# Timing of the prefetch and hi/lo split of the first gate-weight block, ahead of the layer-0 partial FFN passes

A Trainium2 kernel in Tile, reviewed for correctness before it was run.

## The reference

~~~python
import jax
import jax.numpy as jnp
from jax import lax
import numpy as np
D_MODEL = 2048
BATCH = 1
SEQ = 256
DEPTH = 2
GRID_W = 64
CTX_LEN = 256
N_MIXERS = 4
NORM_EPS = 1e-6
POOL_WINDOWS = (2, 4, 8, 16)
POOL_GROUP = D_MODEL // len(POOL_WINDOWS)
NA_HEAD_DIM = 64
NA_HEADS = D_MODEL // NA_HEAD_DIM
NA_KH = 8
NA_KW = 16
ROPE_BASE = 10000.0
SG_CHUNK = 128
SG_WIDTH = D_MODEL
SG_GROUPS = 16
RW_HEAD_DIM = 64
RW_HEADS = D_MODEL // RW_HEAD_DIM
RW_DECAY_LORA = max(32, int(round(1.8 * D_MODEL ** 0.5 / 32)) * 32)
RW_ICLR_LORA = max(32, int(round(1.8 * D_MODEL ** 0.5 / 32)) * 32)
RW_GATE_LORA = max(32, int(round(0.6 * D_MODEL ** 0.8 / 32)) * 32)
RW_GN_EPS = 64e-5
D_FF = 5504
kernel_name = "hybrid_pool_natten_gmlp_rwkv7_dit"
def rms_norm(x, g):
    xf = x.astype(jnp.float32)
    y = xf * lax.rsqrt(jnp.mean(xf * xf, axis=-1, keepdims=True) + NORM_EPS)
    return (y * g.astype(jnp.float32)).astype(x.dtype)
def modulate(x, shift, scale):
    return x * (1 + scale) + shift
def conv_ffn(u, w_gate, w_up, conv_w, conv_b, w_down):
    T = u.shape[1]
    gp = jnp.pad(u @ w_gate, ((0, 0), (1, 1), (0, 0)))
    gte = gp[:, :T] * conv_w[0] + gp[:, 1:T + 1] * conv_w[1] + gp[:, 2:] * conv_w[2] + conv_b
    return (jax.nn.silu(gte) * (u @ w_up)) @ w_down
def pool_mix(u, w, b, scale):
    B, T, D = u.shape
    uf = u.astype(jnp.float32)
    t = jnp.arange(T)
    parts = []
    for g, win in enumerate(POOL_WINDOWS):
        left, right = win // 2, win - 1 - win // 2
        ug = uf[..., g * POOL_GROUP:(g + 1) * POOL_GROUP]
        cs = jnp.cumsum(jnp.pad(ug, ((0, 0), (left + 1, right), (0, 0))), axis=1)
        window_sum = cs[:, win:win + T] - cs[:, :T]
        count = (jnp.minimum(t + right, T - 1) - jnp.maximum(t - left, 0) + 1).astype(jnp.float32)
        parts.append(window_sum / count[None, :, None] - ug)
    p = jnp.stack(parts, axis=2).astype(u.dtype)
    y = jnp.einsum('btgc,gcd->btgd', p, w).reshape(B, T, D) + b
    return y * scale
def axial_rope(t):
    T, dh = t.shape[1], t.shape[-1]
    half = dh // 2
    pos = jnp.arange(T)
    inv_freq = ROPE_BASE ** (-jnp.arange(0, half, 2, dtype=jnp.float32) / half)
    def rotate(u, p):
        ang = p.astype(jnp.float32)[:, None] * inv_freq
        cos, sin = jnp.cos(ang)[:, None], jnp.sin(ang)[:, None]
        u1, u2 = jnp.split(u, 2, axis=-1)
        return jnp.concatenate([u1 * cos - u2 * sin, u1 * sin + u2 * cos], axis=-1)
    tf = t.astype(jnp.float32)
    out = jnp.concatenate([rotate(tf[..., :half], pos // GRID_W),
                           rotate(tf[..., half:], pos % GRID_W)], axis=-1)
    return out.astype(t.dtype)
def neighbourhood_attention(a_ctx, a_lat, w_qkv, rpb, w_o, need_ctx_out):
    B, T, D = a_lat.shape
    L = a_ctx.shape[1]
    H, dh = NA_HEADS, NA_HEAD_DIM
    rows = T // GRID_W
    kh, kw = min(NA_KH, rows), NA_KW
    scale = dh ** -0.5
    f32 = jnp.float32
    qkv = (a_lat @ w_qkv).reshape(B, T, 3, H, dh)
    q, k, v = axial_rope(qkv[:, :, 0]), axial_rope(qkv[:, :, 1]), qkv[:, :, 2]
    kvc = (a_ctx @ w_qkv[:, D:]).reshape(B, L, 2, H, dh)
    kc, vc = kvc[:, :, 0], kvc[:, :, 1]
    y_ctx = None
    if need_ctx_out:
        qc = (a_ctx @ w_qkv[:, :D]).reshape(B, L, H, dh)
        s = jnp.einsum('bqhd,bkhd->bhqk', qc, kc, preferred_element_type=f32) * scale
        p = jax.nn.softmax(s, axis=-1).astype(vc.dtype)
        y_ctx = jnp.einsum('bhqk,bkhd->bqhd', p, vc).reshape(B, L, D) @ w_o
    q_rows = q.reshape(B, rows, GRID_W, H, dh).transpose(1, 0, 3, 2, 4)
    to_grid = lambda z: z.reshape(B, rows, GRID_W, H, dh).transpose(0, 3, 1, 2, 4)
    k_grid, v_grid = to_grid(k), to_grid(v)
    col = jnp.arange(GRID_W)
    col_start = jnp.clip(col - kw // 2, 0, GRID_W - kw)
    col_ok = (col[None, :] >= col_start[:, None]) & (col[None, :] < col_start[:, None] + kw)
    band_ok = jnp.tile(col_ok, (1, kh))
    dc = jnp.clip(col[None, :] - col[:, None], -(kw - 1), kw - 1) + NA_KW - 1
    rpb_cols = rpb[:, :, dc]
    n_loc = kh * GRID_W
    def row_block(args):
        r, q_r = args
        rs = jnp.clip(r - kh // 2, 0, rows - kh)
        k_band = lax.dynamic_slice_in_dim(k_grid, rs, kh, axis=2).reshape(B, H, n_loc, dh)
        v_band = lax.dynamic_slice_in_dim(v_grid, rs, kh, axis=2).reshape(B, H, n_loc, dh)
        dr = rs + jnp.arange(kh) - r + NA_KH - 1
        bias = rpb_cols[:, dr].transpose(0, 2, 1, 3).reshape(H, GRID_W, n_loc)
        s_loc = jnp.einsum('bhqd,bhkd->bhqk', q_r, k_band, preferred_element_type=f32) * scale + bias
        s_loc = jnp.where(band_ok, s_loc, -jnp.inf)
        s_ctx = jnp.einsum('bhqd,bkhd->bhqk', q_r, kc, preferred_element_type=f32) * scale
        p = jax.nn.softmax(jnp.concatenate([s_loc, s_ctx], axis=-1), axis=-1).astype(v_band.dtype)
        return (jnp.einsum('bhqk,bhkd->bhqd', p[..., :n_loc], v_band)
                + jnp.einsum('bhqk,bkhd->bhqd', p[..., n_loc:], vc))
    o = lax.map(row_block, (jnp.arange(rows), q_rows))
    y_lat = o.transpose(1, 0, 3, 2, 4).reshape(B, T, D) @ w_o
    return y_ctx, y_lat
def spatial_gating_mix(u, w_in, b_in, norm_g, w_s, b_s, w_o):
    B, T, _ = u.shape
    z = jax.nn.gelu(u @ w_in + b_in)
    zu, zv = jnp.split(z, 2, axis=-1)
    zv = rms_norm(zv, norm_g).reshape(B, T // SG_CHUNK, SG_CHUNK, SG_GROUPS, SG_WIDTH // SG_GROUPS)
    zv = jnp.einsum('gpq,bnqgc->bnpgc', w_s, zv) + b_s.T[:, :, None]
    return (zu * zv.reshape(B, T, SG_WIDTH)) @ w_o
def rwkv7_project(u, mu, w_rkv, w0, w1, w2, a0, a1, a2, g1, g2, k_k, k_a, need_out):
    B, T, D = u.shape
    f32 = jnp.float32
    heads = lambda z: z.reshape(z.shape[:-1] + (RW_HEADS, RW_HEAD_DIM)).astype(f32)
    prev = jnp.pad(u, ((0, 0), (1, 0), (0, 0)))[:, :T] - u
    nxt = jnp.pad(u, ((0, 0), (0, 1), (0, 0)))[:, 1:] - u
    shifted = lambda n: u + prev * mu[0, n] + nxt * mu[1, n]
    xw, xk, xv, xa = shifted(1), shifted(2), shifted(3), shifted(4)
    k = heads(xk @ w_rkv[1])
    v = heads(xv @ w_rkv[2])
    kk = k * heads(k_k)
    kk = kk * lax.rsqrt(jnp.maximum(jnp.sum(kk * kk, axis=-1, keepdims=True), 1e-12))
    ka = heads(k_a)
    decay, key, iclr = [], [], []
    for d in range(2):
        logw = -jax.nn.softplus(-(w0[d] + jnp.tanh(xw @ w1[d]) @ w2[d])) - 0.5
        decay.append(jnp.exp(-jnp.exp(heads(logw))))
        a = jax.nn.sigmoid(heads(a0[d] + (xa @ a1[d]) @ a2[d]))
        iclr.append(a)
        key.append(k * (1.0 + (a - 1.0) * ka))
    r = g = None
    if need_out:
        r = heads(shifted(0) @ w_rkv[0])
        g = jax.nn.sigmoid(shifted(5) @ g1) @ g2
    return dict(r=r, g=g, v=v, kk=kk, k=key, w=decay, a=iclr)
def wkv_scan(state0, w, k, v, kk, a, r, reverse):
    tm = lambda z: jnp.moveaxis(z, 1, 0)
    xs = (tm(w), tm(k), tm(v), tm(kk), tm(a)) + ((tm(r),) if r is not None else ())
    def step(S, inp):
        w_t, k_t, v_t, kk_t, a_t = inp[:5]
        S = (S * w_t[:, :, None, :]
             - jnp.einsum('bhvk,bhk->bhv', S, kk_t)[..., None] * (kk_t * a_t)[:, :, None, :]
             + v_t[..., None] * k_t[:, :, None, :])
        y = jnp.einsum('bhvk,bhk->bhv', S, inp[5]) if len(inp) == 6 else None
        return S, y
    S, ys = lax.scan(step, state0, xs, reverse=reverse)
    return S, (None if r is None else jnp.moveaxis(ys, 0, 1))
def rwkv7_readout(p, ys, r_k, ln_g, ln_b, w_o, dtype):
    f32 = jnp.float32
    hs = (RW_HEADS, RW_HEAD_DIM)
    y = ys[0] + ys[1]
    mean = jnp.mean(y, axis=-1, keepdims=True)
    var = jnp.mean(jnp.square(y - mean), axis=-1, keepdims=True)
    y = (y - mean) * lax.rsqrt(var + RW_GN_EPS)
    y = y * ln_g.reshape(hs).astype(f32) + ln_b.reshape(hs).astype(f32)
    rk = r_k.astype(f32)
    bonus = (jnp.sum(p['r'] * p['k'][0] * rk, axis=-1, keepdims=True)
             + jnp.sum(p['r'] * p['k'][1] * rk, axis=-1, keepdims=True)) * p['v']
    out = (y + bonus).reshape(y.shape[:2] + (-1,)).astype(dtype) * p['g']
    return out @ w_o
def rwkv7_mix(a_ctx, a_lat, mu, w_rkv, w0, w1, w2, a0, a1, a2, g1, g2, k_k, k_a, r_k,
              ln_g, ln_b, w_o, need_ctx_out):
    proj = lambda u, need: rwkv7_project(u, mu, w_rkv, w0, w1, w2, a0, a1, a2, g1, g2, k_k, k_a, need)
    pc, pl = proj(a_ctx, need_ctx_out), proj(a_lat, True)
    B = a_lat.shape[0]
    s0 = jnp.zeros((B, RW_HEADS, RW_HEAD_DIM, RW_HEAD_DIM), jnp.float32)
    yc_dirs, yl_dirs = [], []
    for d in range(2):
        rev = d == 1
        s_ctx, yc = wkv_scan(s0, pc['w'][d], pc['k'][d], pc['v'], pc['kk'], pc['a'][d], pc['r'], rev)
        _, yl = wkv_scan(s_ctx, pl['w'][d], pl['k'][d], pl['v'], pl['kk'], pl['a'][d], pl['r'], rev)
        yc_dirs.append(yc)
        yl_dirs.append(yl)
    y_lat = rwkv7_readout(pl, yl_dirs, r_k, ln_g, ln_b, w_o, a_lat.dtype)
    y_ctx = rwkv7_readout(pc, yc_dirs, r_k, ln_g, ln_b, w_o, a_ctx.dtype) if need_ctx_out else None
    return y_ctx, y_lat
def setup_inputs(seed: int = 0) -> dict:
    key = jax.random.key(seed)
    keys = iter(jax.random.split(key, 64))
    f32 = jnp.float32
    D, F = D_MODEL, D_FF
    nrm = lambda shape, s: jax.random.normal(next(keys), shape, f32) * s
    gain = lambda shape: 1.0 + nrm(shape, 0.02)
    nA, nB, nC, nD = [len(range(m, DEPTH, N_MIXERS)) for m in range(N_MIXERS)]
    inp = {}
    inp['x'] = nrm((BATCH, SEQ, D), 1.0)
    inp['c'] = nrm((BATCH, D), 1.0)
    inp['ctx'] = nrm((BATCH, CTX_LEN, D), 1.0)
    inp['c_ctx'] = nrm((D,), 1.0)
    inp['norm1_g'] = gain((DEPTH, D))
    inp['norm2_g'] = gain((DEPTH, D))
    inp['w_mod'] = nrm((DEPTH, D, 6 * D), 0.5 * D ** -0.5)
    inp['b_mod'] = nrm((DEPTH, 6 * D), 0.02)
    inp['ffn_w_gate'] = nrm((DEPTH, D, F), D ** -0.5)
    inp['ffn_w_up'] = nrm((DEPTH, D, F), D ** -0.5)
    inp['ffn_conv_w'] = nrm((DEPTH, 3, F), 3 ** -0.5)
    inp['ffn_conv_b'] = nrm((DEPTH, F), 0.02)
    inp['ffn_w_down'] = nrm((DEPTH, F, D), F ** -0.5)
    inp['final_norm_g'] = gain((D,))
    inp['pool_w'] = nrm((nA, len(POOL_WINDOWS), POOL_GROUP, POOL_GROUP), POOL_GROUP ** -0.5)
    inp['pool_b'] = nrm((nA, D), 0.02)
    inp['pool_scale'] = gain((nA, D))
    inp['na_w_qkv'] = nrm((nB, D, 3 * D), D ** -0.5)
    inp['na_rpb'] = nrm((nB, NA_HEADS, 2 * NA_KH - 1, 2 * NA_KW - 1), 0.1)
    inp['na_w_o'] = nrm((nB, D, D), D ** -0.5)
    inp['sg_w_in'] = nrm((nC, D, 2 * SG_WIDTH), D ** -0.5)
    inp['sg_b_in'] = nrm((nC, 2 * SG_WIDTH), 0.02)
    inp['sg_norm_g'] = gain((nC, SG_WIDTH))
    inp['sg_w_s'] = nrm((nC, SG_GROUPS, SG_CHUNK, SG_CHUNK), SG_CHUNK ** -0.5)
    inp['sg_b_s'] = gain((nC, SG_GROUPS, SG_CHUNK))
    inp['sg_w_o'] = nrm((nC, SG_WIDTH, D), SG_WIDTH ** -0.5)
    inp['rw_mu'] = jax.random.uniform(next(keys), (nD, 2, 6, D), f32, 0.0, 0.5)
    inp['rw_w_rkv'] = nrm((nD, 3, D, D), D ** -0.5)
    inp['rw_w0'] = jax.random.uniform(next(keys), (nD, 2, D), f32, -6.0, 0.0)
    inp['rw_w1'] = nrm((nD, 2, D, RW_DECAY_LORA), D ** -0.5)
    inp['rw_w2'] = nrm((nD, 2, RW_DECAY_LORA, D), 0.5 * RW_DECAY_LORA ** -0.5)
    inp['rw_a0'] = nrm((nD, 2, D), 0.1)
    inp['rw_a1'] = nrm((nD, 2, D, RW_ICLR_LORA), D ** -0.5)
    inp['rw_a2'] = nrm((nD, 2, RW_ICLR_LORA, D), 0.5 * RW_ICLR_LORA ** -0.5)
    inp['rw_g1'] = nrm((nD, D, RW_GATE_LORA), D ** -0.5)
    inp['rw_g2'] = nrm((nD, RW_GATE_LORA, D), RW_GATE_LORA ** -0.5)
    inp['rw_k_k'] = 0.85 + nrm((nD, D), 0.02)
    inp['rw_k_a'] = gain((nD, D))
    inp['rw_r_k'] = nrm((nD, RW_HEADS, RW_HEAD_DIM), 0.1)
    inp['rw_ln_g'] = gain((nD, D))
    inp['rw_ln_b'] = nrm((nD, D), 0.02)
    inp['rw_w_o'] = nrm((nD, D, D), D ** -0.5)
    return inp
def reference(x, c, ctx, c_ctx, norm1_g, norm2_g, w_mod, b_mod, ffn_w_gate, ffn_w_up, ffn_conv_w,
              ffn_conv_b, ffn_w_down, final_norm_g, pool_w, pool_b, pool_scale, na_w_qkv, na_rpb,
              na_w_o, sg_w_in, sg_b_in, sg_norm_g, sg_w_s, sg_b_s, sg_w_o, rw_mu, rw_w_rkv, rw_w0,
              rw_w1, rw_w2, rw_a0, rw_a1, rw_a2, rw_g1, rw_g2, rw_k_k, rw_k_a, rw_r_k, rw_ln_g,
              rw_ln_b, rw_w_o):
    B, T, D = x.shape
    h, hc = x, ctx
    silu_c, silu_cc = jax.nn.silu(c), jax.nn.silu(c_ctx)
    for i in range(DEPTH):
        m, j = i % N_MIXERS, i // N_MIXERS
        last = i == DEPTH - 1
        ml = (silu_c @ w_mod[i] + b_mod[i]).reshape(B, 6, 1, D)
        mc = (silu_cc @ w_mod[i] + b_mod[i]).reshape(6, 1, 1, D)
        a_lat = modulate(rms_norm(h, norm1_g[i]), ml[:, 0], ml[:, 1])
        ctx_read = (not last) or m in (1, 3)
        a_ctx = modulate(rms_norm(hc, norm1_g[i]), mc[0], mc[1]) if ctx_read else None
        if m == 0:
            y_lat = pool_mix(a_lat, pool_w[j], pool_b[j], pool_scale[j])
            y_ctx = None if last else pool_mix(a_ctx, pool_w[j], pool_b[j], pool_scale[j])
        elif m == 1:
            y_ctx, y_lat = neighbourhood_attention(a_ctx, a_lat, na_w_qkv[j], na_rpb[j], na_w_o[j], not last)
        elif m == 2:
            y_lat = spatial_gating_mix(a_lat, sg_w_in[j], sg_b_in[j], sg_norm_g[j], sg_w_s[j], sg_b_s[j], sg_w_o[j])
            y_ctx = None if last else spatial_gating_mix(a_ctx, sg_w_in[j], sg_b_in[j], sg_norm_g[j],
                                                         sg_w_s[j], sg_b_s[j], sg_w_o[j])
        else:
            y_ctx, y_lat = rwkv7_mix(a_ctx, a_lat, rw_mu[j], rw_w_rkv[j], rw_w0[j], rw_w1[j], rw_w2[j],
                                     rw_a0[j], rw_a1[j], rw_a2[j], rw_g1[j], rw_g2[j], rw_k_k[j],
                                     rw_k_a[j], rw_r_k[j], rw_ln_g[j], rw_ln_b[j], rw_w_o[j], not last)
        h = h + ml[:, 2] * y_lat
        h = h + ml[:, 5] * conv_ffn(modulate(rms_norm(h, norm2_g[i]), ml[:, 3], ml[:, 4]),
                                    ffn_w_gate[i], ffn_w_up[i], ffn_conv_w[i], ffn_conv_b[i], ffn_w_down[i])
        if not last:
            hc = hc + mc[2] * y_ctx
            hc = hc + mc[5] * conv_ffn(modulate(rms_norm(hc, norm2_g[i]), mc[3], mc[4]),
                                       ffn_w_gate[i], ffn_w_up[i], ffn_conv_w[i], ffn_conv_b[i], ffn_w_down[i])
    return rms_norm(h, final_norm_g)
_drawn_inputs = setup_inputs
def setup_inputs(seed=0):
    import zlib
    import numpy as np
    out = dict(_drawn_inputs(seed))
    spreads = {}
    factors = {'norm1_g': 8.0,
     'norm2_g': 6.47,
     'ffn_conv_b': 8.0,
     'final_norm_g': 7.788,
     'pool_b': 8.0,
     'pool_scale': 8.0,
     'na_rpb': 64.0}
    for name, (base, spread) in spreads.items():
        noise = np.random.default_rng([zlib.crc32(name.encode()), seed]).standard_normal(out[name].shape)
        drawn = base * np.exp(spread * noise) if base else spread * noise
        out[name] = jnp.asarray(drawn.astype(out[name].dtype))
    for name, factor in factors.items():
        out[name] = (out[name] * factor).astype(out[name].dtype)
    return out
~~~

## The kernel before

This version passed the check below.

Parts that the change does not touch are left out, as marked.

~~~python
from contextlib import ExitStack
import numpy as np
import concourse.bass as bass
import concourse.tile as tile
from concourse import mybir
from concourse.masks import make_identity
from concourse._compat import with_exitstack
F32 = mybir.dt.float32
F32R = mybir.dt.float32r
AF = mybir.ActivationFunctionType
ALU = mybir.AluOpType
AX = mybir.AxisListType
PSUM = bass.MemoryType.PSUM
P = 128
D = 2048
KT = D // P
T = 256
F = 5504
NF = F // P
H = 32
W = 64
EPS = 1e-6
MASKED = -1.0e30
PAD = 8
POOL_WINDOWS = (2, 4, 8, 16)
NS = 8
NC = 6
LEAD = 18
RATE = 20
PMAX = 30
PACE = 3.5
NRH = 3
GATES = (16, 22)
_VEC = [
# ... lines 35 to 40 left out
_OFF = {}
# ... lines 42 to 45 left out
NVEC = _n
@with_exitstack
def kernel_body(ctx: ExitStack, tc: tile.TileContext, xT, cxT, wmod, wg, wu, wd, wp,
                         wq, wv, wo, vec, cc, rope, inv, strips, out):
    nc = tc.nc
    main = ctx.enter_context(tc.tile_pool(name="main", bufs=1))
    wst = ctx.enter_context(tc.tile_pool(name="wst", bufs=3))
    whp = ctx.enter_context(tc.tile_pool(name="whp", bufs=3))
    ap0 = ctx.enter_context(tc.tile_pool(name="ap0", bufs=1))
    pp = ctx.enter_context(tc.tile_pool(name="pp", bufs=1, space=PSUM))
    nbank = [None]
    def bank(tag, name):
        if tag == "d" and nbank[0] is not None:
            nbank[0] += 1
            if nbank[0] % 4 == 0:
                tag = "m"
        return pp.tile([P, 512], F32, tag=tag, bufs={"gu": 4, "d": 3, "m": 1}[tag], name=name)
    def flat(a):
        return a.rearrange("p s t -> p (s t)")
    vt = main.tile([P, NVEC], F32, name="vt")
# ... lines 66 to 69 left out
    ones = main.tile([P, P], F32, name="ones")
    nc.gpsimd.memset(ones, 1.0)
    minus_half = main.tile([P, 4], F32, name="minus_half")
    nc.gpsimd.memset(minus_half, -0.5)
    ident = main.tile([P, P], F32, name="ident")
    make_identity(nc, ident)
    sc2 = main.tile([P, KT, 2], F32, name="sc2")
    nc.sync.dma_start(sc2, cc)
    nc.scalar.activation(sc2, sc2, AF.Silu)
    hl = main.tile([P, KT, T], F32, name="hl")
# ... lines 80 to 82 left out
    RING = {"wst": 3, "wm": 2, "wa": 1}
    rooms = ["wst"] * 3 + ["wm"] * 2 + ["wa"]
    def lend(ks):
        rooms[:] = [r for r in rooms if r in RING or r in ks] + [k for k in ks if k not in rooms]
    def stage(name):
        r = rooms.pop(0)
        rooms.append(r)
        if r in RING:
            return wst.tile([P, 1024], F32, tag=r, bufs=RING[r], name=name)
        return ap0.tile([P, 1024], F32, tag=f"A{r}", name=name)
    LAST = [None]
# ... lines 94 to 101 left out
    def split(ts, name, share=0):
        parts = []
        for j, (t, n) in enumerate(ts):
            turn[0] += 1
            pools = [whp] * 3 + extra
            pool = pools[turn[0] % len(pools)]
            hi = pool.tile([P, 1024], F32R, tag="wh", name=f"{name}h{j}")
            lo = pool.tile([P, 1024], F32R, tag="wl", name=f"{name}l{j}")
            with ExitStack() as behind:
                for ins in hold:
                    behind.enter_context(tc.issue_after(ins))
                nc.scalar.copy(hi[:, :n], t[:, :n])
                eng = nc.gpsimd if share and turn[0] % share == 0 else nc.vector
                eng.tensor_tensor(lo[:, :n], t[:, :n], hi[:, :n].bitcast(F32), op=ALU.subtract)
            parts.append((hi, lo))
# ... lines 117 to 131 left out
    def mod_pe(chs, sc, pool):
        ps = bank("m", f"mod{chs[0]}")
        for c, ch in enumerate(chs):
            for g in range(4):
                ts = load(lambda a, b: wmod[0, ch, g, :, a:b], 2048, f"wm0_{ch}_{g}")
                for j in range(4):
                    at = 32 * (4 * g + j) + 30 - 2 * c
                    nc.tensor.matmul(ps[32 * j : 32 * j + 32, :], sc[:, at : at + 32],
                                     ts[j // 2][0][:, 512 * (j % 2) : 512 * (j % 2) + 512],
                                     start=(c == 0 and g == 0), stop=(ch == chs[-1] and g == 3),
                                     tile_position=(0, 32 * j))
                if ch == chs[-1] and g == 3:
                    ev = pool.tile([P, 512], F32, tag="t2", name=f"modev{ch}")
# ... lines 145 to 147 left out
        with tc.high_priority() if ch in (0, 4, 8, 16) else ExitStack():
# ... lines 149 to 151 left out
            for c, ch in enumerate(chs):
                r = main.tile([P, 4, 2], F32, name=f"modT0_{ch}")
                nc.vector.tensor_reduce(out=r, in_=by_row(p2, 2 * c), axis=AX.X, op=ALU.add)
                finish_mod(0, ch, r)
    m0 = main.tile([P, 4, 4, 2], F32, name="modT0")
    for q in range(4):
        modT[0, 20 + q] = m0[:, q]
    m1 = main.tile([P, 24, 4, 2], F32, name="modT1")
    for ch in range(24):
        modT[1, ch] = m1[:, ch]
    def mod_pieces(pool):
        sums = pool.tile([P, 32, 16], F32, name="modr")
# ... lines 164 to 166 left out
        def fold(acc, at, name):
            t = f0.tile([P, 512], F32, tag="t2", name=f"modu_{name}")
# ... lines 169 to 173 left out
        def staged(name):
            tags.append(tags.pop(0))
            if tags[-1] == "macc":
                return pool.tile([P, 1024], F32, tag="macc", bufs=1, name=name)
            return wst.tile([P, 1024], F32, tag="wm", bufs=RING["wm"], name=name)
        def sums_of(name):
            return wst.tile([P, 1024], F32, tag="wa", bufs=1, name=name).rearrange("p (s n) -> p s n", s=2)
# ... lines 181 to 262 left out
    class Norm:
        def __init__(self, streams, pool, name, ends=1):
            self.streams, self.pool, self.name, self.ends = streams, pool, name, ends
            self.n = T * len(streams)
            self.acc = None
            self.last = []
        def add(self, h_of, k):
            sq = self.pool.tile([P, 512], F32, tag="t2", name=f"{self.name}q{k}")
            with self.urgent(k):
                for s in self.streams:
                    nc.scalar.activation(sq[:, T * s : T * s + T], h_of(s)[:, k, :], AF.Square)
                if k >= KT - self.ends:
                    self.last.append(sq)
                elif self.acc is None:
                    self.acc = sq
                else:
                    nc.vector.tensor_tensor(self.acc[:, : self.n], self.acc[:, : self.n], sq[:, : self.n], op=ALU.add)
        def urgent(self, k):
            return tc.high_priority() if self.ends > 1 and k >= KT - self.ends - 1 else ExitStack()
        def totals(self):
            nj = self.n // P
            sqs = [self.acc] + self.last
            na = len(sqs)
            ps = bank("d", f"{self.name}s")
            for i, sq in enumerate(sqs):
# ... lines 288 to 290 left out
            v = main.tile([P, 4], F32, name=f"{self.name}v")[:, :nj]
# ... lines 292 to 296 left out
        def spread(self, v, js, pb):
            dg = self.pool.tile([P, 512], F32, tag="t2", name=f"{self.name}d{js[0]}")
            for i, j in enumerate(js):
                nc.vector.tensor_scalar(dg[:, P * i : P * i + P], ident, v[:, j : j + 1], None, op0=ALU.mult)
            n = P * len(js)
            nc.tensor.matmul(pb[:, :n], ones, dg[:, :n], start=True, stop=True)
            return pb
# ... lines 304 to 313 left out
    A = {}
    def normalise(l, which, h_of, streams, rstd, pool, ks=range(KT), keep=A):
        for k in ks:
            a = ap0.tile([P, 2, 2, T], F32R, tag=f"A{k}", name=f"A{k}_{l}_{which}")
            y = pool.tile([P, 2, T], F32, tag="t2", name=f"nrm{l}{which}{k}")
            for s in streams:
# ... lines 320 to 322 left out
                nc.scalar.activation(a[:, 0, s, :], y[:, s], AF.Identity, bias=M(l, which, k, s))
                if l == 0 and k % 2 and k < 12:
                    nc.scalar.activation(y[:, s], y[:, s], AF.Identity, bias=M(l, which, k, s))
                    nc.gpsimd.tensor_tensor(a[:, 1, s, :], y[:, s], a[:, 0, s, :].bitcast(F32), op=ALU.subtract)
# ... lines 327 to 329 left out
            keep[k] = a
            if l == 1 and k == 1:
                hold[:] = [ins.ins]
    chunks = [list(range(f, min(f + 4, NF))) for f in range(0, NF, 4)]
    v_first = []
    with ExitStack() as ph0:
        p0 = ph0.enter_context(tc.tile_pool(name="p0", bufs=1, reuse_waits="tile"))
        f0 = ph0.enter_context(tc.tile_pool(name="f0", bufs=6, reuse_waits="tile"))
        hc = p0.tile([P, KT, T], F32, name="hc")
        away = ph0.enter_context(tc.tile_pool(name="away", bufs=1, space=bass.MemoryType.DRAM))
        home = [away.tile([P, 4, 2, T], F32, name=f"home{g}") for g in range(4)]
        def h_of(s):
            return hc if s else hl
        def act_tile(name, dt):
            return f0.tile([P, 2, 512], dt, tag="act", bufs=7, name=name)
        PART = {}
        wsh = p0.tile([P, 2, NS, 2], F32, name="wsh")
        def late(f):
            res = []
            for q in range(2):
# ... lines 350 to 352 left out
                else:
                    with ExitStack() as now:
                        if f == NC:
                            now.enter_context(tc.high_priority())
                        r = f0.tile([P, 512], F32, tag="t2", name=f"late{f}_{q}")
# ... lines 358 to 363 left out
        def gate0(f, pg, pu):
            g1 = f0.tile([P, 2, T], F32, tag="t2", name=f"g1_{f}")
# ... lines 366 to 371 left out
            sg = f0.tile([P, 512], F32, tag="t2", name=f"sg_{f}")
            nc.scalar.activation(sg, flat(g1), AF.Silu)
            nc.vector.tensor_tensor(sg, sg, pu, op=ALU.mult)
            if f == NS - 1:
                a = mp.tile([P, 2, 512], F32R, tag="macc", bufs=1, name=f"act_{f}")
# ... lines 377 to 384 left out
        HELD = {}
        late_norm = []
        with ExitStack() as phs:
            st = phs.enter_context(tc.tile_pool(name="st", bufs=2, reuse_waits="tile"))
            sc = st.tile([P, 32 * KT + 30], F32, bufs=1, name="sc")
# ... lines 390 to 398 left out
            rs1 = st.tile([P, 512], F32, bufs=1, name="rs1")
            nc.scalar.copy(rs1, pr)
            n2 = Norm(both, p0, "n2")
            n2.acc = p0.tile([P, 512], F32, name="n2acc")
            nc.gpsimd.memset(n2.acc, 0.0)
            n2.pool = f0
            WP = T + 2 * PAD
            pads = []
            for j in range(2):
                t = st.tile([P, 2, WP], F32, bufs=1, name=f"pad{j}")
# ... lines 409 to 411 left out
            for j in range(2):
                t = st.tile([P, 158], F32, bufs=1, name=f"sh{j}")
                nc.gpsimd.memset(t, 0.0)
                shs.append(t)
            READY = set()
# ... lines 417 to 433 left out
            STEPS = (9, 9, 9, 9, 13, 13, 17, 17)
            def windows(pad, win, name):
                src, w = pad, 1
                while w < win:
                    n = WP - 2 * w + 1
                    if w == 1:
                        dst = st.tile([P, 2, WP], F32, tag="ws", name=name)[:, 0 : pad.shape[1]]
# ... lines 441 to 448 left out
            def parts_of(pf, k):
                ph = ap0.tile([P, 2, 2, T], F32R, tag=f"A{k}", name=f"ph{k}")
# ... lines 451 to 460 left out
            def mixer(g):
                win = POOL_WINDOWS[g]
                inv_t = st.tile([P, T], F32, bufs=1, tag="inv", name=f"inv{g}")
                nc.sync.dma_start(inv_t, inv[:, g, :])
                gsc = st.tile([P, 8], F32, bufs=1, name=f"gsc{g}")
                gbi = st.tile([P, 8], F32, bufs=1, name=f"gbi{g}")
                pa = []
                banks = []
                if g == 0:
                    z = ap0.tile([P, 1024], F32, tag="A6", name="z")[:, 0:T]
# ... lines 471 to 476 left out
                    for k in range(4):
                        if k % 2 == 0:
                            room = ap0.tile([P, 2, 2, T], F32, tag=f"A{4 + k // 2}", name=f"pf{k}")
# ... lines 480 to 489 left out
                        for s in both:
                            v = pfs[k][:, s, :]
                            nc.scalar.activation(v, v, AF.Copy, scale=M(0, 1, k, s))
                            nc.vector.scalar_tensor_tensor(v, z, M(0, 0, k, s), v, op0=ALU.mult, op1=ALU.add)
                        pa.append(parts_of(pfs[k], k))
                    yield
                    banks = [bank("gu", f"pm0_{m}") for m in range(4)]
                    for i in range(4):
                        for m in range(4):
                            pool_mm(banks[m], parts, pa, i, m)
                for i in range(4 if g else 0):
                    k = 4 * g + i
                    pad = pads[k % 2]
                    y = f0.tile([P, 2, T], F32, tag="t2", name=f"py{k}")
                    for s in both:
                        nc.vector.scalar_tensor_tensor(y[:, s], h_of(s)[:, k, :], M(0, 1, k, s), rs1[:, T * s : T * s + T],
                                                       op0=ALU.mult, op1=ALU.mult)
                        nc.scalar.activation(pad[:, s, PAD : PAD + T], y[:, s], AF.Identity, bias=M(0, 0, k, s))
                    pf = f0.tile([P, 2, T], F32, tag="t2", name=f"pf{k}")
                    pooled(pf, pad, inv_t, win, f"ws{k}")
                    pa.append(parts_of(pf, k))
                    if i == 3:
                        parts = ld(wp[g], f"wp{g}")
                    yield
                nc.vector.tensor_tensor(gsc, modT[0, 8 + g].rearrange("p i s -> p (i s)"), V("ps")[:, 8 * g : 8 * g + 8],
                                        op=ALU.mult)
                nc.vector.tensor_tensor(gbi, gsc, V("pb")[:, 8 * g : 8 * g + 8], op=ALU.mult)
                for m in range(4):
                    if banks:
                        ps = banks[m]
                    else:
                        ps = bank("d", f"pm{g}_{m}")
                        for i in range(4):
                            pool_mm(ps, parts, pa, i, m)
                    k = 4 * g + m
                    y = f0.tile([P, 2, T], F32, tag="t2", name=f"pz{k}")
                    for s in both:
                        j = 2 * m + s
                        v = ps[:, T * s : T * s + T]
                        if g == 0 and s == 0:
                            nc.vector.tensor_scalar(y[:, s], v, gsc[:, j : j + 1], gbi[:, j : j + 1],
                                                    op0=ALU.mult, op1=ALU.add)
                        else:
                            nc.scalar.activation(y[:, s], v, AF.Identity, scale=gsc[:, j : j + 1], bias=gbi[:, j : j + 1])
                        eng = nc.vector if g == 0 and s == 0 else nc.gpsimd
                        eng.tensor_tensor(h_of(s)[:, k, :], h_of(s)[:, k, :], y[:, s], op=ALU.add)
                    if g:
                        n2.add(h_of, k)
                    if m % 2:
                        yield
                for i in range(4):
                    k = 4 * g + i
                    a = ap0.tile([P, 2, 2, T], F32R, tag=f"A{k}", name=f"Ad{k}")
                    for s in both:
                        nc.scalar.activation(a[:, 0, s, :], h_of(s)[:, k, :], AF.Copy, scale=M(0, 4, k, s))
                        nc.vector.scalar_tensor_tensor(a[:, 1, s, :], h_of(s)[:, k, :], M(0, 4, k, s),
                                                       a[:, 0, s, :].bitcast(F32), op0=ALU.mult, op1=ALU.subtract)
                    A[k] = a
                    if i == 1:
                        yield
                yield
                for m in range(0 if g else 4):
                    n2.add(h_of, m)
                yield
            sums = []
            def early_shifts(g, c, sh, ts):
                pw = bank("d", f"pw{g}_{c}")
                for i in range(4):
                    at = 32 * i + 30 - 2 * c
                    for jj, (t, n) in enumerate(ts):
                        w = t.rearrange("p (f c) -> p f c", c=512)
                        nc.tensor.matmul(pw[32 * i : 32 * i + 32, 256 * jj : 256 * jj + 256], sh[:, at : at + 32],
                                         w[:, :, P * i : P * i + P], start=True, stop=True, tile_position=(0, 32 * i))
                if (g, c) == (0, 0):
                    sums[:] = [act_tile("shsum", F32)[:, 0]]
                    nc.scalar.copy(sums[0], pw)
                    return
                old = sums[0]
                if (g, c) == (3, 0):
                    sums[0] = flat(st.tile([P, 2, WP], F32, tag="ws", name="shlast"))[:, 0:512]
                nc.vector.tensor_tensor(sums[0], old, pw, op=ALU.add)
            def partial(g, sh, between):
                step = 0
                c = 0
                for fa in range(0, NS, 4):
                    for q, (nm, wsrc) in enumerate((("g", wg), ("u", wu))):
                        if step:
                            ahead.clear()
                        if ahead:
                            ts, parts = ahead
                        else:
                            ts = load(lambda a, b: wsrc[0, fa + a // 512 : fa + b // 512, :, 512 * g : 512 * g + 512]
                                      .rearrange("f p c -> p f c"), 2048, f"wc{nm}{g}_{fa}")
                            parts = split(ts, f"wc{nm}{g}_{fa}")
                        for j in range(4):
                            f = fa + j
                            between(2 * step)
                            if j == (3 if fa == 0 and q == 0 else 0):
                                need(20 * g + 21)
                                assert g in READY
                                early_shifts(g, c, sh, ts)
                            if f >= NC:
                                if g == 0:
                                    HELD[f, q] = bank("gu", f"c{nm}_{f}")
                                ps = HELD[f, q]
                                first, final = g == 0, g == 3
                            else:
                                ps = bank("d", f"c{nm}{g}_{f}")
                                first = final = True
                            hi, lo = parts[j // 2]
                            for i in range(4):
                                o = 512 * (j % 2) + P * i
                                xh, xl = flat(A[4 * g + i][:, 0]), flat(A[4 * g + i][:, 1])
                                nc.tensor.matmul(ps, hi[:, o : o + P], xh, start=(first and i == 0), stop=False)
                                nc.tensor.matmul(ps, hi[:, o : o + P], xl, start=False, stop=False)
                                ins = nc.tensor.matmul(ps, lo[:, o : o + P], xh, start=False, stop=(final and i == 3))
                                if i == 1:
                                    between(2 * step + 1)
                            step += 1
                            first_tile.append(ins.ins)
                            if f >= NC:
                                continue
                            if g == 0:
                                if q == 0:
                                    PART[f] = act_tile(f"part{f}", F32)
                                nc.scalar.copy(PART[f][:, q], ps)
                            else:
                                ins = nc.vector.tensor_tensor(PART[f][:, q], PART[f][:, q], ps, op=ALU.add)
                                if g == 3:
                                    added.append(ins.ins)
                        c += 1
                        if g < 3 or q == 0:
                            continue
                        p2 = bank("d", f"pt{fa}")
                        for i in range(4):
                            nc.tensor.transpose(p2[:, P * i : P * i + P], sums[0][:, P * i : P * i + P], ident)
                        for qq in range(2):
                            nc.vector.tensor_reduce(out=wsh[:, qq, fa : fa + 4, :], in_=by_row(p2, fa + 2 * qq), axis=AX.X,
                                                    op=ALU.add)
            lend(range(7, KT))
            ahead = []
            first_tile = []
            first = mix = mixer(0)
            for n in (0, 8, 11, 13, 17, 17, 17):
                need(n)
                if n == 17 and not ahead:
                    ahead.append(load(lambda a, b: wg[0, a // 512 : b // 512, :, 0:512].rearrange("f p c -> p f c"), 2048,
                                      "wcg0_0"))
                elif len(ahead) == 1:
                    ahead.append(split(ahead[0], "wcg0_0"))
                next(mix)
            rstd = None
            BACK = {(2, 31): range(4, 8), (3, 9): range(8, 12), (3, 17): ()}
            for g in range(4):
                lend((range(8, KT), [*range(12, KT), *range(4)], range(8), range(4, 12))[g])
                mix = mixer(g + 1) if g < 3 else None
                todo = [20 * g + 20 + n for n in STEPS] if g < 3 else []
                last = [14]
                F = {}
                rstd = n2.acc
                def between(half):
                    if g or half > 1:
                        with tc.issue_after(first_tile[0]) if (g, half) == (0, 2) else ExitStack():
                            need(min(20 * g + LEAD + RATE * (half + 1) // 32, 20 * g + LEAD + PMAX))
                    if (g, half) == (0, 4):
                        next(first)
                    if (g, half) in BACK:
                        lend(BACK[g, half])
                    if g == 3 and half == NRH:
                        n2.total = n2.totals()
                        n2.power(n2.total)
                    if g == 3 and half == NRH + 1:
                        nc.scalar.copy(rstd, n2.spread(n2.total, range(4), bank("d", "n2b")))
                        late_norm.append(rstd)
                    if todo and done[0] > todo[0] and half >= last[0] + 2:
                        last[0] = half
                        todo.pop(0)
                        next(mix)
                    k = (half - NRH - 1) // 2
                    if g == 3 and 0 <= k < 12 and (half - NRH) % 2:
                        with ExitStack() as behind:
                            for ins in shifted + added[-2:-1]:
                                behind.enter_context(tc.issue_after(ins))
                            normalise(0, 3, h_of, both, rstd, f0, range(k, k + 1), keep=F)
                    e = (half - 14) // 2
                    if g == 3 and half % 2 == 0 and 0 <= e < 8:
                        with tc.issue_after(LAST[0]):
                            nc.sync.dma_start(home[e // 2][:, :, e % 2], h_of(e % 2)[:, 4 * (e // 2) : 4 * (e // 2) + 4, :])
                    if g == 3 and half in GATES:
                        e = GATES.index(half)
                        acts[e], _ = gate0(e, *late(e))
                partial(g, shs[g % 2], between)
                for n in todo:
                    need(n)
                    next(mix)
            need(81)
            nbank[0] = 0
            A.update(F)
        whx = ph0.enter_context(tc.tile_pool(name="whx", bufs=1, reuse_waits="tile"))
        mp = ph0.enter_context(tc.tile_pool(name="mp", bufs=1, reuse_waits="tile"))
        quad = mp.tile([P, 4, 32], F32, name="quad")
        extra.append(whx)
        pieces = mod_pieces(mp)
        owed = [0.0]
        scaled = [False]
        kept = [False]
        unscaled = [3]
        def part():
            cost = next(pieces, 1e9)
            if cost == "scaled":
                scaled[0] = True
            elif cost == "kept":
                kept[0] = unscaled[0] > 0
            else:
                owed[0] -= cost
        def pump():
            rooms[:] = ["wst"] * 3
            owed[0] += PACE
            while owed[0] > 0.0 and not kept[0]:
                part()
        def gu_mm(ps, parts, ks):
            for k in ks:
                hi, lo = parts[k // 8]
                c = P * (k % 8)
                xh, xl = flat(A[k][:, 0]), flat(A[k][:, 1])
                nc.tensor.matmul(ps, hi[:, c : c + P], xh, start=(k == 0), stop=False)
                nc.tensor.matmul(ps, hi[:, c : c + P], xl, start=False, stop=False)
                nc.tensor.matmul(ps, lo[:, c : c + P], xh, start=False, stop=(k == KT - 1))
        def gu0(f):
            res = []
            both_parts = []
            for nm, wsrc in (("g", wg), ("u", wu)):
                parts = ld(wsrc[0, f], f"w{nm}0_{f}")
                if f > NS:
                    pump()
                ps = bank("gu", f"{nm}0_{f}")
                gu_mm(ps, parts, range(12 if f == NS else KT))
                res.append(ps)
                both_parts.append(parts)
            for ps, parts in zip(res, both_parts) if f == NS else ():
                gu_mm(ps, parts, range(12, KT))
            return res
        n3 = Norm(both, f0, "n3", 2)
        def down0(c, fs, acts, after=None):
            n = len(fs)
            last = c == len(chunks) - 1
            while c > 2 and not scaled[0]:
                part()
            for mg in range(4):
                parts = split(load(lambda a, b: wd[0, mg, :, fs[0] + a // 512 : fs[0] + b // 512, :], 512 * n, f"wd0_{c}_{mg}"),
                              f"wd0_{c}_{mg}")
                if c > 0:
                    pump()
                for m in range(4):
                    ps = bank("d", f"d0_{c}_{mg}_{m}")
                    for i in range(n):
                        hi, lo = parts[i // 2]
                        o = 512 * (i % 2) + P * m
                        xh, xl = acts[i]
                        nc.tensor.matmul(ps, hi[:, o : o + P], xh, start=(i == 0), stop=False)
                        nc.tensor.matmul(ps, hi[:, o : o + P], xl, start=False, stop=False)
                        nc.tensor.matmul(ps, lo[:, o : o + P], xh, start=False, stop=(i == n - 1))
                    k = 4 * mg + m
                    if last:
                        with n3.urgent(k):
                            for s in both:
                                nc.vector.scalar_tensor_tensor(h_of(s)[:, k, :], ps[:, T * s : T * s + T], M(0, 5, k, s),
                                                               h_of(s)[:, k, :], op0=ALU.mult, op1=ALU.add)
                        n3.add(h_of, k)
                    else:
                        y = f0.tile([P, 2, T], F32, tag="t2", name=f"dy{c}_{k}") if c else None
                        for s in both:
                            v = ps[:, T * s : T * s + T]
                            if c == 0:
                                nc.scalar.copy(h_of(s)[:, k, :], v)
                                continue
                            if scaled[0]:
                                nc.scalar.activation(y[:, s], v, AF.Copy, scale=M(0, 5, k, s))
                            else:
                                nc.scalar.copy(y[:, s], v)
                            nc.gpsimd.tensor_tensor(h_of(s)[:, k, :], h_of(s)[:, k, :], y[:, s], op=ALU.add)
                if after is not None:
                    after()
            unscaled[0] -= 1
            kept[0] = kept[0] and unscaled[0] > 0
        r6 = late(NC)
        normalise(0, 3, h_of, both, rstd, f0, range(12, KT))
        res = gu0(NS)
        acts[NC], sg = gate0(NC, *r6)
        rest = [e for e in range(NS) if e not in acts]
        def more():
            e = rest.pop(0) if rest else None
            if e is not None:
                acts[e], _ = gate0(e, *late(e))
        while rest and rest[0] < 4:
            more()
        down0(0, chunks[0], [acts[f] for f in chunks[0]], more)
# ... lines 787 to 789 left out
        for c, fs in enumerate(chunks):
# ... lines 791 to 795 left out
            down0(c - 1, chunks[c - 1], [acts[f] for f in chunks[c - 1]])
        prev = (len(chunks) - 1, chunks[-1], [acts[f] for f in chunks[-1]])
        down0(*prev)
        for _ in pieces:
# ... lines 800 to 806 left out
    with ExitStack() as ph2:
        f1 = ph2.enter_context(tc.tile_pool(name="f1", bufs=8, reuse_waits="tile"))
        whx = ph2.enter_context(tc.tile_pool(name="whx1", bufs=3, reuse_waits="tile"))
# ... lines 810 to 816 left out
        B = {}
        def norm_b(ks):
            for k in ks:
                a = ap0.tile([P, 2, 2, T], F32R, tag=f"A{k}", name=f"B{k}")[:, 0]
                y = f1.tile([P, 512], F32, tag="t2", name=f"nrmB{k}")[:, 0:T]
                nc.vector.scalar_tensor_tensor(y, hl[:, k, :], M(1, 4, k, 0), rstd[:, 0:T], op0=ALU.mult, op1=ALU.mult)
                nc.scalar.activation(a[:, 0], y, AF.Identity, bias=M(1, 3, k, 0))
                if k % 2:
                    z = f1.tile([P, 512], F32, tag="t2", name=f"nrmBz{k}")[:, 0:T]
# ... lines 826 to 833 left out
        def gu1(f):
            res = []
            pre = None
            if f == 0:
# ... lines 838 to 843 left out
                norm_b(range(KT))
            elif f == 2:
                hold.clear()
            for q, (nm, wsrc) in enumerate((("g", wg), ("u", wu))):
# ... lines 848 to 858 left out
        def gate1(f, banks):
            res = []
            for nm, ps in zip("gu", banks):
                e = f1.tile([P, 512], F32, tag="t2", name=f"e{nm}_{f}")[:, 0:T]
# ... lines 863 to 866 left out
            g1 = f1.tile([P, 512], F32, tag="t2", name=f"g1b_{f}")[:, 0:T]
# ... lines 868 to 872 left out
            sg = f1.tile([P, 512], F32, tag="t2", name=f"sgb_{f}")[:, 0:T]
            nc.scalar.activation(sg, g1, AF.Silu)
            nc.vector.tensor_tensor(sg, sg, pu, op=ALU.mult)
            a = f1.tile([P, 2, T], F32R, tag="act", bufs=8, name=f"actb_{f}")
# ... lines 877 to 882 left out
        def down1(c, fs, acts, after=None):
            n = len(fs)
            last = c == len(chunks) - 1
            for mg in range(4):
                parts = split(load(lambda a, b: wd[1, mg, :, fs[0] + a // 512 : fs[0] + b // 512, :], 512 * n, f"wd1_{c}_{mg}"),
                              f"wd1_{c}_{mg}")
                for m in range(4):
# ... lines 890 to 911 left out
                    else:
                        y = f1.tile([P, 2, T], F32, tag="t2", name=f"dy1_{c}_{k}")
                        nc.scalar.activation(flat(y), ps, AF.Copy, scale=M(1, 5, k, 0))
                        for q in range(2):
                            nc.gpsimd.tensor_tensor(hl[:, k, :], hl[:, k, :], y[:, q], op=ALU.add)
                    if after is not None and 4 * mg + m == 1:
                        after()
        prev = None
        for c, fs in enumerate(chunks):
# ... lines 921 to 923 left out
            for f in fs:
                banks = gu1(f)
                if prev is None or f != fs[-1]:
                    gate(f, banks)
            if prev is not None:
                down1(*prev, lambda: gate(f, banks))
            prev = (c, fs, acts)
# ... lines 931 to 934 left out
        rs = f1.tile([P, 2, T], F32, tag="t2", name="rs5")
# ... lines 936 to 944 left out
def _values(bank, nc, ld, A, wv, g, before, pv):
    pv.extend(bank("gu", f"v{g}_{i}") for i in range(4))
    for kg in range(4):
        parts = ld(wv[g, kg], f"wv{g}_{kg}")
        if before is not None:
            before(range(4 * kg, 4 * kg + 4))
        for i in range(4):
# ... lines 952 to 961 left out
def _attention(tc, ap0, bank, ld, A, M, hl, wq, wv, wo, rope, strips, ident, v_first):
# ... lines 963 to 967 left out
    with ExitStack() as es:
        op = es.enter_context(tc.tile_pool(name="op", bufs=1, reuse_waits="tile"))
        at = es.enter_context(tc.tile_pool(name="at", bufs=2, reuse_waits="tile"))
        rp = op.tile([P, 2, T], F32, name="rp")
        nc.sync.dma_start(rp, rope)
        sts = []
        for j in range(2):
            t = op.tile([P, 10 * W], F32, name=f"strip{j}")
# ... lines 976 to 978 left out
        for j in range(2):
            t = op.tile([P, 2, T], F32R, name=f"qz{j}")
            nc.gpsimd.memset(t.bitcast(F32), 0.0)
            qzs.append(t)
        O = {}
        perm = list(range(16, 32)) + list(range(16))
        def rot(x, name):
            sh = at.tile([P, T], F32, tag="rot", bufs=1, name=name)
# ... lines 987 to 990 left out
        def v_group(g):
# ... lines 992 to 996 left out
            v = at.tile([P, 4, 512], F32, tag="v", name=f"vt{g}")
# ... lines 998 to 1000 left out
        KEYS = {}
        def kq_tile(m):
# ... lines 1003 to 1013 left out
            kt = at.tile([P, 512], F32, tag="kt", bufs=1, name=f"kt{m}")
            nc.scalar.copy(kt, ps)
            rot(kt[:, :T], f"rk{m}")
            ks = at.tile([P, 2, 512], F32R, tag="ks", name=f"ks{m}")
# ... lines 1018 to 1032 left out
            qt = at.tile([P, T], F32, tag="qt", bufs=1, name=f"qt{m}")
# ... lines 1034 to 1036 left out
            qd = at.tile([P, 2, T], F32R, tag="qd", name=f"qd{m}")
# ... lines 1038 to 1045 left out
        def scores(m, b, r):
# ... lines 1047 to 1059 left out
            sb = at.tile([P, 512], F32, tag="sb", bufs=3, name=f"sb{h}_{r}")
            nm = at.tile([P, 1], F32, tag="nm", name=f"nm{h}_{r}")
# ... lines 1062 to 1064 left out
            sm = at.tile([P, 1], F32, tag="sm", name=f"sm{h}_{r}")
# ... lines 1066 to 1074 left out
        def attend(m, v, vc):
            pts = [None, None]
            def finish():
# ... lines 1078 to 1083 left out
                O[m] = op.tile([P, T], F32, name=f"O{m}")
                nc.scalar.copy(O[m], po[:, :T])
            probs = {}
            for i in range(6):
                if i == 1 and ending:
                    ending.pop()()
                if 2 <= i:
                    b, r = divmod(i - 2, 2)
                    if r == 0:
                        pts[b] = at.tile([P, 4, T], F32, tag="pt", name=f"pt{2 * m + b}")
# ... lines 1094 to 1110 left out
        for g in range(4):
            v = v_group(g)
            for j in range(4):
                m = 4 * g + j
                for i, _ in enumerate(kq_tile(m)):
                    if i == 4 and m:
                        queue.append(attend(m - 1, *prev))
                    step()
                prev = v, P * j
        queue.append(attend(KT - 1, *prev))
        X = {}
        def x_tile(k):
            a = ap0.tile([P, 2, 2, T], F32R, tag=f"A{k}", name=f"oA{k}")[:, 0]
# ... lines 1124 to 1149 left out
        for m in range(2):
# ... lines 1151 to 1153 left out
            for ks in (range(4), range(4, 8), range(8, 12), range(12, KT - 2)):
                o_mm(ps, parts, ks)
                if len(ks) == 4:
                    step()
        while queue:
# ... lines 1159 to 1164 left out
        for m in range(KT):
            if m < len(early):
                o_end(early[m][0], m)
                continue
# ... lines 1169 to 1204 left out
def kernel(**inputs):
    import concourse.bacc as _bacc
    from concourse.bass_utils import run_bass_kernel_spmd as _run
    I = {k: np.asarray(v) for k, v in inputs.items()}
# ... lines 1209 to 1247 left out
    aps = {k: nc.dram_tensor(k, a.shape, mybir.dt.from_np(a.dtype), kind="ExternalInput").ap() for k, a in arrays.items()}
    out = nc.dram_tensor("out", (P, KT, T), F32, kind="ExternalOutput").ap()
# ... lines 1250 to 1255 left out
~~~

## The change

The first block of gate weights (`wcg0_0`) is needed as soon as `partial(0)` starts. The change loads it right after `need(13)`, and splits it into its hi and lo F32R parts in the same turn, instead of spreading load and split over two of the `need(17)` turns. The DMA and the split can then run beneath the rest of `mixer(0)`, so that TensorE finds its weights ready. The contents of `ahead`, and the way `partial` uses it, stay the same.

~~~diff
--- before.py
+++ after.py
@@ -631,12 +631,11 @@
             first_tile = []
             first = mix = mixer(0)
             for n in (0, 8, 11, 13, 17, 17, 17):
                 need(n)
-                if n == 17 and not ahead:
+                if n == 13:
                     ahead.append(load(lambda a, b: wg[0, a // 512 : b // 512, :, 0:512].rearrange("f p c -> p f c"), 2048,
                                       "wcg0_0"))
-                elif len(ahead) == 1:
                     ahead.append(split(ahead[0], "wcg0_0"))
                 next(mix)
             rstd = None
             BACK = {(2, 31): range(4, 8), (3, 9): range(8, 12), (3, 17): ()}
~~~

## The check

The check is the build for the chip, then a run in the instruction-level simulator with its race detector on. The run must end, and the outputs must be finite and agree with the reference within bounds. The ways it can end:

A. it passes
B. a data race: two accesses to the same memory (SBUF, PSUM or DRAM) that nothing orders, a PSUM bank conflict among them
C. a semaphore race: a wait that different increments can meet, or an increment or clear that is not ordered with a wait and can change what the wait sees
D. deadlock or hang: instructions wait on each other for ever, whether the build finds the cycle, the simulator stops, or the run times out
E. NaN or inf turns up in an output or on the way
F. wrong values: finite, but they differ from the reference by more than the check allows
G. a read of memory that was never written or still holds another tile's data, or an access out of bounds
H. the build refuses the kernel: no space, an operand or instruction that the hardware rules do not allow, or a check of the builder such as low-precision accumulation
I. the chip stops the program with an error

## The review, before the run

**List protocol: safe.** 13 occurs once in `(0, 8, 11, 13, 17, 17, 17)`, so `ahead` ends as `[ts, parts]`. That is what `ts, parts = ahead` expects. Values, dtypes and shapes do not change.

**Split slots (`wh`, `wl`, 3 each): safe.** `parts` of `wp0` must exist before the `yield` that precedes `pool_mm`. Eight `next` calls have to end at the `n2.add` yield, so that earlier yield belongs to the third call, before the new load. `wp0` takes two slots and `ahead` takes the third. The second `ahead` part waits for the `pool_mm` calls, which do not need `ahead`. No other split falls in between, so the order is as before.

**PSUM: safe.** The "gu", "d" and "m" banks are requested in the same order as before.

**Staging rooms: the place to distrust.** The raw tiles `ts` are not free after the split. `early_shifts(g, c, sh, ts)` reads both of them as the moving operand. For g=0 this happens only at `j == 3`, after `between(6)` and `need(20 * g + 21)`. The two rooms are therefore held from the load until that matmul.

That matmul also needs `sh`, guarded by `assert g in READY`. Each g has five chunks of four pieces. The thresholds 9, 13, 17 and 21 fit the order 0, 4, 8, 16, 12. The shift chunk 12 is then pieces 17 to 20, and `sh` depends on all four.

Each piece loads 2048 columns, which is two tiles. `lend(range(7, KT))` gives 6 ring rooms plus A7..A15, 15 in all, handed out in rotation.

*Before the change:* `ahead` was loaded after piece 17. Pieces 18 to 20 add 6 tiles, and 10 by piece 22. The rotation does not come round to the held rooms before `early_shifts`.

*After the change:* `ahead` is loaded after piece 13. Pieces 14 to 20 add 14 tiles.
- Assuming nothing is staged before `lend`, 26 mod tiles and 2 for `wp0` come first. 28 mod 15 = 13, so `ahead` sits in A14 and A15.
- Pieces 14 to 17 take wst×3, wm×2, wa, A7 and A8.
- `lend(range(8, KT))` drops room 7, and the rotation continues at A9.
- Piece 18 takes A9 and A10; piece 19 takes A11 and A12; piece 20 takes A13 and **A14**.

Each A tag has one slot (`ap0`, `bufs=1`). The second tile of piece 20 can be written only once the first `ahead` tile is released. That release waits for the `pw0_0` matmuls, which wait for `sh`. `sh` waits for the chunk-12 sum, whose j=2 and j=3 matmuls read that second tile of piece 20. This is a cycle, and no scheduling freedom breaks it, because the order of first writes within a tag is fixed.

The count depends little on hidden lines. Without the `wp0` tiles, `ahead` would sit in A12 and A13, and piece 20 would claim both. A collision confined to the three-slot `wst` tag might escape, and the count does not land there.

**Races and stale reads:** Tile orders the conflicting accesses to these tiles through tile dependencies, and the change adds no manual synchronisation. The same cycle is why a stale read cannot happen: the second writer is made to wait.

**Numerics:** unchanged.

The least trusted place is the life of the `ahead` staging tiles from the new load to `early_shifts(0, 0)`, against the 15-room rotation. The cycle should appear when the schedule is built.

Chances: A 11%, B 1%, C 1%, D 83%, E 0.5%, F 1%, G 1%, H 1%, I 0.5%.

Forecast: D.

## The result

The version deadlocked.

~~~text
DeadlockException: Deadlock detected!
Tile wm0_12_3_1024_618 (needed by I-619, InstDMACopy from kernel.py::99) is waiting for a slot of tag 'A14' of pool 'ap0' (bufs=1); all of that tag's slots are held by wcg0_0_0_428.
Tile inv2_1623 (needed by I-1624, InstDMACopy from kernel.py::464) is waiting for a slot of tag 'inv' of pool 'st' (bufs=1); all of that tag's slots are held by inv1_918.
Tile wm0_1_0_0_644 (needed by I-645, InstDMACopy from kernel.py::99) is waiting for a slot of tag 'A15' of pool 'ap0' (bufs=1); all of that tag's slots are held by wcg0_0_1024_430.
Tile wm0_5_2_1024_815 (needed by I-816, InstDMACopy from kernel.py::99) is waiting for a slot of tag 'wst' of pool 'wst' (bufs=3); all of that tag's slots are held by wm0_1_0_1024_646, wm0_1_1_0_683, wm0_1_1_1024_685.
Tile wcg0_4_0_845 (needed by I-846, InstDMACopy from kernel.py::99) is waiting for a slot of tag 'wm' of pool 'wst' (bufs=2); all of that tag's slots are held by wm0_1_2_0_709, wm0_1_2_1024_711.
Tile wm0_9_0_0_887 (needed by I-888, InstDMACopy from kernel.py::99) is waiting for a slot of tag 'wa' of pool 'wst' (bufs=1); all of that tag's slots are held by wcu0_0_0_725.
Tile wm0_2_2_0_1416 (needed by I-1417, InstDMACopy from kernel.py::99) is waiting for a slot of tag 'A0' of pool 'ap0' (bufs=1); all of that tag's slots are held by Ad0_558.
Tile wm0_9_0_1024_889 (needed by I-890, InstDMACopy from kernel.py::99) is waiting for a slot of tag 'A8' of pool 'ap0' (bufs=1); all of that tag's slots are held by wcu0_0_1024_727.
Tile wm0_2_2_1024_1418 (needed by I-1419, InstDMACopy from kernel.py::99) is waiting for a slot of tag 'A1' of pool 'ap0' (bufs=1); all of that tag's slots are held by Ad1_563.
Tile wcu1_0_0_1431 (needed by I-1432, InstDMACopy from kernel.py::99) is waiting for a slot of tag 'A2' of pool 'ap0' (bufs=1); all of that tag's slots are held by Ad2_568.
Tile wcu1_0_1024_1433 (needed by I-1434, InstDMACopy from kernel.py::99) is waiting for a slot of tag 'A3' of pool 'ap0' (bufs=1); all of that tag's slots are held by Ad3_573.
Tile wm0_9_1_0_910 (needed by I-911, InstDMACopy from kernel.py::99) is waiting for a slot of tag 'A9' of pool 'ap0' (bufs=1); all of that tag's slots are held by wm0_1_3_0_754.
Tile wm0_9_1_1024_912 (needed by I-913, InstDMACopy from kernel.py::99) is waiting for a slot of tag 'A10' of pool 'ap0' (bufs=1); all of that tag's slots are held by wm0_1_
  line 1249, in kernel: with tile.TileContext(nc, schedule_with_timeline_sim=True) as tc:
~~~

## The repair

A later version passed the same check. Against the failing version:

~~~diff
--- before.py
+++ after.py
@@ -625,23 +625,24 @@
                             nc.tensor.transpose(p2[:, P * i : P * i + P], sums[0][:, P * i : P * i + P], ident)
                         for qq in range(2):
                             nc.vector.tensor_reduce(out=wsh[:, qq, fa : fa + 4, :], in_=by_row(p2, fa + 2 * qq), axis=AX.X,
                                                     op=ALU.add)
             lend(range(7, KT))
             ahead = []
             first_tile = []
             first = mix = mixer(0)
             for n in (0, 8, 11, 13, 17, 17, 17):
-                need(n)
-                if n == 13:
+                if n == 17 and not ahead:
+                    need(15)
                     ahead.append(load(lambda a, b: wg[0, a // 512 : b // 512, :, 0:512].rearrange("f p c -> p f c"), 2048,
                                       "wcg0_0"))
                     ahead.append(split(ahead[0], "wcg0_0"))
+                need(n)
                 next(mix)
             rstd = None
             BACK = {(2, 31): range(4, 8), (3, 9): range(8, 12), (3, 17): ()}
             for g in range(4):
                 lend((range(8, KT), [*range(12, KT), *range(4)], range(8), range(4, 12))[g])
                 mix = mixer(g + 1) if g < 3 else None
                 todo = [20 * g + 20 + n for n in STEPS] if g < 3 else []
                 last = [14]
                 F = {}
~~~

## Which parts matter

Each of these was run through the same check:

- only the part of the repair at lines 639 to 639 (from `next(mix)`) of the failing version: deadlocked, as before

## Why

The fault is the distance between the new load of `wcg0_0` and the last reader of its two tiles.

The branch `if n == 13:` loads `wcg0_0` straight after `need(13)`. The split in the same trip does not free the raw tiles. `early_shifts(g, c, sh, ts)` still reads both as the moving operand, and for g=0 that happens only at `j == 3`, after `between(6)` and `need(20 * g + 21)`.

**Where the tiles land.** `stage` takes the first of `rooms` and puts it at the back. After `lend(range(7, KT))` there are 15 rooms: wst×3, wm×2, wa, A7 to A15. Thirteen pieces of two tiles make 26, and the two `wp0` tiles make 28. 28 mod 15 = 13, so `wcg0_0` takes A14 and A15. The message confirms this: A14 is held by `wcg0_0_0_428` and A15 by `wcg0_0_1024_430`.

**Where the next pieces land.** Pieces 14 to 17 take wst×3, wm×2, wa, A7 and A8. `lend(range(8, KT))` then drops room 7. Piece 18 takes A9 and A10, piece 19 takes A11 and A12, and piece 20 takes A13 and A14. Piece 20 is the fourth piece of chunk 12. Its second tile is `wm0_12_3_1024_618`, the waiter in the first line of the message. The next tile, `wm0_1_0_0_644`, waits for A15.

**The cycle.** In code order the holder `wcg0_0_0` comes first, then the waiter `wm0_12_3_1024`, then the `early_shifts` matmul that would let the holder go.
- The A14 tag has one slot, so the waiter's DMA needs that matmul to be done.
- The matmul reads `sh`, guarded by `assert g in READY`.
- `sh` needs the sum of chunk 12, and `mod_pe` reads the waiter for j = 2 and 3 of that sum.

The lines that fill `sh` are left out. Its need of chunk 12 is inferred from that assert, from `need(20 * g + 21)` and from the order of the tile names.

The other waiters that the message shows before it breaks off come later in code, such as `inv2_1623` behind `inv1_918`. They read as work stuck behind this cycle, though no run separates them.

**The version before** loaded after piece 17, at 36 mod 15 = 6, in A7 and A8. Six tiles then complete chunk 12, in A9 to A14, and nothing collides.

**The repair** loads after `need(15)` and runs `need(n)` only afterwards. 32 mod 15 = 2, so the tiles sit in the third `wst` room and the first `wm` room. Ten tiles follow up to piece 20: wm, wa, A7, A8, then A9 to A14. The rotation does not return to the held rooms before chunk 12 is complete. It returns to `wst` with pieces 21 and 22, which belong to chunk 1 and which this shift does not need. The cycle is removed, not hidden.

The condition `n == 17 and not ahead` takes the load off the trip with n == 13. `need(15)` ahead of the load, with `need(n)` moved below the branch, then puts it after piece 15. Had `need(n)` stayed on top, piece 17 would come before the load and `need(15)` would do nothing; by the same count that is the place of the version before and would fit too (not run).

The run with only the added `need(n)` before `next(mix)` still deadlocked. The load stayed after piece 13, so that line alone cures nothing. The rest of the repair was not run alone. Load and split still share one trip in the repair, so joining them was not the fault.

By the same count, a load after piece 14 leaves 12 tiles against 13 free rooms and would also fit (not run).

## On a chip

It could do no harm on a chip, because the deadlock is raised while the `TileContext` is scheduled and no program comes out of the build. This rests on the tool message and its line 1249; nothing shown speaks of the chip's behaviour.

## The review in hindsight

The review was right in letter and cause. The deciding step was to see that the split does not end the life of `ts`, because `early_shifts(g, c, sh, ts)` reads the raw tiles much later. It then counted the rotation with real numbers: "28 mod 15 = 13, so `ahead` sits in A14 and A15", and piece 20 takes "A13 and **A14**". The message shows the two `wcg0_0` tiles in A14 and A15, and the second tile of piece 20 waiting for A14.

The count needed an assumption about lines left out, that nothing is staged before `lend`. The review said so and tried the count without the `wp0` tiles, which also collides. It also ran the count for the version before, which explains why that one passes. No real flaw stands out.

## What to carry to other kernels

When a prefetch is moved earlier, find the last reader of the raw staging tile, not only the split or cast that follows the load. Count every tile that the rotating buffers hand out between the new load and that reader. If the rotation comes back to a tag whose slots are all held until that reader, with a tile that the reader itself depends on, the build deadlocks. Two pieces made the difference here: a load after piece 13 deadlocked and a load after piece 15 passed.
